# A change to a kernel

A Trainium2 kernel in raw Bass. Each change is traced through the code before it is run; then its result is given, and at the end why.

## The inputs

From the reference program:

~~~python
D_MODEL = 1024
BATCH = 1
SEQ = 128
DEPTH = 2
DEC_BATCH = 1
DEC_SEQ = 512
PAST_LEN = 128
GRID_W = 64
CONV_WIDTH = 256
NA_HEADS = 4
NA_HEAD_DIM = 64
NA_WIDTH = NA_HEADS * NA_HEAD_DIM
NA_KH = 8
NA_KW = 16
MLA_HEADS = 4
MLA_Q_LORA = 256
MLA_KV_LORA = 128
MLA_NOPE_DIM = 64
MLA_ROPE_DIM = 32
MLA_V_DIM = 64
MLA_WIDTH = MLA_HEADS * MLA_V_DIM
FN_GROUPS = 4
FN_GROUP_DIM = 64
FN_WIDTH = FN_GROUPS * FN_GROUP_DIM
MIX_WIDTH = CONV_WIDTH + NA_WIDTH + MLA_WIDTH + FN_WIDTH
PROJ_SIZES = (CONV_WIDTH, CONV_WIDTH, CONV_WIDTH, NA_WIDTH, NA_WIDTH, NA_WIDTH, MLA_Q_LORA, MLA_KV_LORA, MLA_ROPE_DIM, FN_WIDTH)
PROJ_WIDTH = sum(PROJ_SIZES)
N_EXPERTS = 16
N_EXPERT_GROUPS = 4
EXPERTS_PER_GROUP = N_EXPERTS // N_EXPERT_GROUPS
TOP_K = 2
EXPERT_FF = 256
ROPE_THETA = 10000.0
Q_BLOCK = 128
EPS = 1e-6
NEG_INF = -1e30
kernel_name = 'hybrid_flow_conv_na_mla_fnet_moe_step'
~~~

The reference program's inputs, by name, type and shape:

~~~text
x_prompt: float32 [1, 128, 1024]
x_sample: float32 [1, 512, 1024]
cache_na_k: float32 [1, 2, 4, 128, 64]
cache_na_v: float32 [1, 2, 4, 128, 64]
cache_mla_ckv: float32 [1, 2, 128, 128]
cache_mla_krope: float32 [1, 2, 128, 32]
c: float32 [1, 1024]
c_ctx: float32 [1024]
w_ada: float32 [2, 1024, 6144]
b_ada: float32 [2, 6144]
norm1: float32 [2, 1024]
norm2: float32 [2, 1024]
w_in: float32 [2, 1024, 2208]
conv_w: float32 [2, 3, 256]
na_rpb: float32 [2, 4, 15, 31]
mla_gq: float32 [2, 256]
mla_wq_up: float32 [2, 256, 384]
mla_gkv: float32 [2, 128]
mla_wkv_up: float32 [2, 128, 512]
w_fn: float32 [2, 256, 256]
w_out: float32 [2, 1024, 1024]
w_router: float32 [1024, 16]
b_router: float32 [16]
w1: float32 [2, 16, 1024, 256]
w3: float32 [2, 16, 1024, 256]
w2: float32 [2, 16, 256, 1024]
norm_f: float32 [1024]
~~~

## The kernel

This version passes the check below. Parts that the changes do not touch are left out, as marked.

~~~python
from contextlib import ExitStack
import numpy as np
import concourse.bass as bass
from concourse import mybir
F32 = mybir.dt.float32
I32 = mybir.dt.int32
ALU = mybir.AluOpType
ACT = mybir.ActivationFunctionType
AX = mybir.AxisListType
P = 128
DEPTH = 2
D = 1024
# ... lines 13 to 15 left out
N_TOK = N_LAT + N_CTX
GRID_W = 64
GRID_H = N_LAT // GRID_W
TL = N_LAT // P
TT = N_TOK // P
HEADS = 4
HD = 64
# ... lines 23 to 25 left out
QK = HD + ROPE
NE = 16
FF = 256
# ... lines 29 to 35 stand in the diff
RING = 6
WIN = [0, 64, 192, 256]
# ... lines 38 to 46 left out
        self.sem, self.per_layer = sem, per_layer
    def at(self, layer, n):
        return layer * self.per_layer + n
# ... lines 50 to 52 left out
        self.copies, self.where, self.copied_at, self.cursor, self.count = {}, {}, {}, 0, 0
# ... lines 54 to 56 left out
    def add(self, key, banks=1, drains=1, at=None):
        key = (self.layer, key)
        if at is None:
            if banks == 2 and self.cursor % 2:
                self.cursor += 1
            b = self.cursor % 8
            self.cursor += banks
        else:
            b = at % 8
        waits = {}
        for c in range(b, b + banks):
            if self.last[c] is not None:
                sem, value = self.last[c]
                waits[sem] = max(waits.get(sem, 0), value)
        self.freed[b] += drains
        self.copies[key] = drains
        for c in range(b, b + banks):
            self.last[c] = (b, self.freed[b])
        self.count += 1
        self.where[key] = (self.count, b, banks, waits)
        self.copied_at[key] = self.freed[b]
# ... lines 78 to 101 left out
def psum_plan():
    plan = PsumPlan()
# ... lines 104 to 107 left out
def layer_plan(plan):
# ... lines 109 to 116 left out
    base = plan.cursor + plan.cursor % 2
    turn = [0]
    def other(key, banks=1, drains=1):
        turn[0] += turn[0] % 2 if banks == 2 else 0
        plan.add(key, banks, drains, at=base + 4 + turn[0] % 4)
# ... lines 122 to 144 left out
    for step in range(len(UNITS) + OUT_LEAD):
# ... lines 146 to 155 left out
        if step in MOD2T_STEPS:
            plan.add(("mod2T", MOD2T_STEPS.index(step)))
    plan.cursor += plan.cursor % 2
    first = plan.cursor
    for key, banks, drains, at in OUT_PLAN:
        plan.add(key, banks, drains, first + at)
    if plan.layer + 1 < DEPTH:
        plan.add(("ada", plan.layer + 1), at=first + 4)
# ... lines 164 to 169 stand in the diff
        if step % 2 == 0:
# ... lines 171 to 179 left out
MOD2T_STEPS = [15, 29]
# ... lines 181 to 187 stand in the diff
PRODUCT_BANK = {"p1": 0, "p6": 1, "p7": 2, "p5": 3}
# ... lines 189 to 201 left out
COMBINE_AT = [6, 2, 4, 6, 2]
X13 = [1, 3]
X2 = [0, 5]
AHEAD = KD
def mixer_kernel(nc, A, O):
    plan = psum_plan()
    ctx = ExitStack()
    with ctx:
# ... lines 210 to 215 left out
        def view(at, *shape, parts=P, p0=0):
            n = int(np.prod(shape))
            v = arena[p0:p0 + parts, at:at + n]
            if len(shape) == 2:
                return v.rearrange("p (a b) -> p a b", a=shape[0])
            if len(shape) == 3:
                return v.rearrange("p (a b c) -> p a b c", a=shape[0], b=shape[1])
            return v
# ... lines 224 to 233 left out
        h2 = view(at_h, TT, D)
# ... lines 235 to 237 left out
        xT = view(at_y, KD, N_TOK)
# ... lines 239 to 243 left out
        ident = view(cut(P), P)
        before = view(cut(P), P)
        ones = view(cut(P), P)
# ... lines 247 to 257 left out
        r_rel2 = view(cut(2 * TT), 2, TT)
        r_rel = r_rel2.rearrange("p a t -> p (a t)")
        r_first_row = view(cut(2 * TT), 2, TT)
# ... lines 261 to 274 left out
        gates = view(cut(2 * TT), 2, TT)
        at_a = cut(HEADS * 768 + 2 * N_TOK)
# ... lines 277 to 284 left out
        hs = view(at_b, 2, D)
# ... lines 286 to 320 left out
        first = [view(at_ring + k * SLOT, SLOT) for k in range(RING)] + ahead[3:5]
# ... lines 322 to 339 left out
        c_raw = view(at_g, KD, 2)
# ... lines 341 to 346 stand in the diff
        def rcut(*shape):
            r_at[0] += int(np.prod(shape))
            return view(r_at[0] - int(np.prod(shape)), *shape)
        r_z = rcut(TT, NE)
        r_s = rcut(TT, NE)
        r_sb = rcut(TT, NE)
        r_best = rcut(2, TT * 4)
        r_mx = rcut(TT * 4)
        r_g = rcut(TT, 4)
        r_gt = rcut(TT, 4)
        r_gm = rcut(TT)
        r_m = rcut(TT, NE)
        r_t = rcut(2, TT, NE)
        r_sel = rcut(2, TT, NE)
        r_mask = rcut(TT, NE)
# ... lines 362 to 367 stand in the diff
        back_i = ints("back_i", 2 * TT)
# ... lines 369 to 373 left out
        x_d = nc.dram_tensor("x_rows", (N_TOK, D), F32, kind="Internal").ap()
# ... lines 375 to 382 stand in the diff
            return ctx.enter_context(nc.semaphore(name))
        def per_layer(name, n):
            return Signal(sem(name), n)
        psum_full = sem("psum_full")
# ... lines 387 to 418 left out
        head_squares, head_eps, head_root, head_rows = (sem(f"head_{n}") for n in ("squares", "eps", "root", "rows"))
        head_columns, head_copied = sem("head_columns"), sem("head_copied")
        root_q, root_kv, root_mixed = (per_layer(n, TT) for n in ("root_q", "root_kv", "root_mixed"))
        eps_added = sem("eps_added")
        q_zeroed = per_layer("q_zeroed", 1)
        slots_zeroed = per_layer("slots_zeroed", 16)
        v_shifted = per_layer("v_shifted", 32)
        kv_squares = per_layer("kv_squares", 2 * TT)
        ckv_raw = per_layer("ckv_raw", TT)
        ckv_ready = per_layer("ckv_ready", TT)
# ... lines 429 to 449 left out
        h2_ready = per_layer("h2_ready", TL)
        h2_shifted = per_layer("h2_shifted", 1)
        bias_summed = per_layer("bias_summed", 1)
        logits_ready = per_layer("logits_ready", 2)
        rexp_ready = per_layer("rexp_ready", 2)
# ... lines 455 to 467 stand in the diff
        cond_step = sem("cond_step")
# ... lines 469 to 472 left out
        hs_first = [sem(f"hs_first{b}") for b in range(2)]
        hsT_full = sem("hsT_full")
# ... lines 475 to 490 left out
        def wait(eng, sem, value):
            eng.wait_ge(sem, value)
            if eng is nc.gpsimd or eng is nc.sync:
                eng.sem_inc(passed, 1)
        def acquire(pe, l, key):
            _, b, banks, waits = plan.where[l, key]
            for s, value in waits.items():
                pe.wait_ge(psum_copied[s], value)
            return ps[:, b * BANK:(b + banks) * BANK]
# ... lines 500 to 502 left out
        def place(l, key):
            _, b, banks, _ = plan.where[l, key]
            return ps[:, b * BANK:(b + banks) * BANK]
        def filled(eng, l, key):
            n, b, banks, _ = plan.where[l, key]
            wait(eng, psum_full, n)
            return ps[:, b * BANK:(b + banks) * BANK]
        copies = {}
        def bank_of(l, key):
            copies[l, key] = copies.get((l, key), 0) + 1
            return psum_copied[plan.where[l, key][1]]
        def copied(eng, l, *keys):
            need = {}
            for key in keys:
                _, b, _, _ = plan.where[l, key]
                need[b] = max(need.get(b, 0), plan.copied_at[l, key])
            for b, value in need.items():
                wait(eng, psum_copied[b], value)
            if eng is nc.tensor:
                eng.sem_inc(passed, 1)
# ... lines 523 to 537 left out
        def _(sp):
# ... lines 539 to 546 left out
            done = sp.alloc_register("experts_loaded")
            turns = sp.alloc_register("turns_loaded")
# ... lines 549 to 552 left out
            for l in range(DEPTH):
# ... lines 554 to 618 left out
                def load_up(e, b, ahead):
                    wait(sp, up_full, sp.snap(done, min_val=0, max_val=160) + ahead + 1)
                    for half in range(2):
                        load_up_half(e, b, half)
                def load_down(e, b, ahead):
                    wait(sp, dn_full, sp.snap(done, min_val=0, max_val=160) + ahead + 1)
                    sp.dma_start(ring(X2[b], 2, D), A["w2"][bass.ds(l, 1), bass.ds(e, 1), :, :]
                                 .rearrange("a b (k p) n -> p (a b k) n", p=P)).then_inc(x2_in[b], 16)
                def expert_rounds():
                    wait(sp, up_full, sp.snap(done, min_val=0, max_val=160) + 1)
                    for half in range(2):
                        wait(sp, wo_used.sem, wo_used.at(l, half + 1))
                        load_up_half(0, 0, half)
                    used(sp, l, NCH - 1)
# ... lines 633 to 639 stand in the diff
                    load_down(1, 1, 1)
                    wait(sp, routed.sem, routed.at(l, 1))
                    n_rounds = sp.value_load(rounds_i[0:1, 0:1], min_val=1, max_val=5)
                    sp.reg_add(turns, turns, n_rounds)
# ... lines 644 to 650 left out
                    with sp.Fori(1, n_rounds * (NE // 2) - 1):
# ... lines 652 to 657 left out
                        sp.reg_add(done, done, 2)
                    rest_of_pair()
                    load_down(NE - 1, 1, 1)
                    sp.reg_add(done, done, 2)
                expert_rounds()
            for t in range(TT):
# ... lines 664 to 669 stand in the diff
            pool.memset(w_r, 0.0).then_inc(setup_done, 1)
# ... lines 671 to 675 left out
            done = pool.alloc_register("experts_done_pool")
            turns = pool.alloc_register("turns_done_pool")
            pool.reg_mov(done, 0)
            pool.reg_mov(turns, 0)
            def inverse_root(n, i, t, root):
                pool.tensor_scalar(stat[:, i, t:t + 1], stat[:, i, t:t + 1], EPS, None, ALU.add).then_inc(eps_added, 1)
                pool.wait_ge(eps_added, n)
                pool.sem_inc(passed, 1)
                pool.tensor_tensor(rstd[:, i, t:t + 1], stat[:, i, t:t + 1], minus_half, ALU.pow).then_inc(root, 1)
            def head_inverse_root(n, t):
                wait(pool, head_squares, n)
# ... lines 687 to 689 left out
            def modulation_inputs(l):
                pool.dma_start(b_ada[l], A["b_ada_q"][l:l + 1].rearrange("a j (g n) -> (a j) g n", n=512)[:, 0, :]
                               .unsqueeze(1).broadcast_to((4, 32, 512))).then_inc(ada_in.sem, 16)
# ... lines 693 to 698 left out
            for l in range(DEPTH):
                ada_bias = A["b_ada_q"][bass.ds(l, 1)].rearrange("a j (g n) -> (a j) g n", n=512)
                wait(pool, x_done, pool.snap(turns, min_val=0, max_val=10) * TT + (TT + 1))
                def row(a, lo, n, parts):
                    return a[bass.ds(l, 1), lo:lo + n].broadcast_to((parts, n))
                for r in range(GRID_H):
# ... lines 705 to 710 stand in the diff
                pool.dma_start(w_fn, A["w_fn"][bass.ds(l, 1)].rearrange("a (k p) n -> p (a k) n", p=P)).then_inc(small_in.sem, 16)
                pool.dma_start(wq_up, A["mla_wq_up"][bass.ds(l, 1)].rearrange("a (k p) n -> p (a k) n", p=P)).then_inc(small_in.sem, 16)
                pool.dma_start(wkv_up, A["mla_wkv_up"][bass.ds(l, 1)].rearrange("a p n -> (a p) n")).then_inc(small_in.sem, 16)
                pool.dma_start(ckvT[:, 512:640], A["ckv_t"][bass.ds(l, 1)].rearrange("a p n -> (a p) n")).then_inc(small_in.sem, 16)
                if l == 0:
# ... lines 716 to 718 left out
                    pool.dma_start(y_d[NE * P:NE * P + P, :], zeros).then_inc(spare_zeroed, 16)
                wait(pool, tab_in.sem, tab_in.at(l, 16 * GRID_H))
                for kind in range(3):
                    first = OFF0 + 15 - 8 * kind
# ... lines 723 to 738 left out
                pool.memset(view(at_d, D), 0.0).then_inc(q_zeroed.sem, 1)
                wait(pool, q_zeroed.sem, q_zeroed.at(l, 1))
                pool.dma_start(h_d.rearrange("(e r p) d -> p r e d", e=NE, r=ROUNDS)[:, 0],
                               view(at_d, D).unsqueeze(1).broadcast_to((P, NE, D))).then_inc(slots_zeroed.sem, 16)
                pool.dma_start(k_n[:, :, 512:640], A["nk_t"][bass.ds(l, 1)].rearrange("a p k n -> (a p) k n")).then_inc(kv_cache_in.sem, 16)
                pool.dma_start(v_n[:, 5, :], A["nv_t"][bass.ds(l, 1)].rearrange("a p n -> (a p) n")).then_inc(kv_cache_in.sem, 16)
# ... lines 745 to 752 left out
                for h in range(HEADS):
                    pool.dma_start(k_m[64:96, h, 512:640], A["krope_t"][bass.ds(l, 1)].rearrange("a p n -> (a p) n")).then_inc(krope_in.sem, 16)
# ... lines 755 to 760 left out
                for n, (dst, src) in enumerate([(O["nk"], k_n[:, :, 640:768]), (O["nv"], v_n[:, 4, :]),
                                                (O["ckv"], ckv_n[:, TL, :]), (O["kr"], kr[:, TL, :])]):
                    dst = dst[bass.ds(l, 1)]
                    dst = dst.rearrange("a p k n -> (a p) k n") if n == 0 else dst.rearrange("a p n -> (a p) n")
                    pool.dma_start(dst, src).then_inc(caches_out.sem, 16)
                pool.dma_start(n2q[0:64, :], A["norm2"][bass.ds(l, 1)].rearrange("a (j n) -> (a j) n", j=2)
                               .unsqueeze(1).broadcast_to((2, 32, 512))).then_inc(n2q_in.sem, 16)
                def mod_row(g, half, c):
                    return mod_d.rearrange("(j c) g n -> c g j n", c=2)[c, g, 2 * half:2 * half + 2, :]\
                        .unsqueeze(0).broadcast_to((P, 2, 512))
                for u, (kind, h, t) in enumerate(UNITS[:SMALL]):
# ... lines 772 to 786 left out
                def shift(t):
# ... lines 788 to 790 left out
                    pool.tensor_tensor(h2[:, t, :], h2[:, t, :], rows[:, 2, t // TL, :], ALU.add).then_inc(h2_ready.sem, 1)
                def scatter(t):
                    for a in range(2):
                        pool.indirect_dma_start(
                            out=h_d, out_offset=bass.IndirectOffsetOnAxis(ap=pos_i[:, a * TT + t:a * TT + t + 1], axis=0),
                            in_=h2[:, t, :], in_offset=None).then_inc(scattered.sem, 16)
# ... lines 797 to 800 left out
                    modulation_inputs(l + 1)
                mixed_root(TL)
                wait(pool, placed.sem, placed.at(l, 1))
                wait(pool, slots_zeroed.sem, slots_zeroed.at(l, 16))
                wait(pool, h2_ready.sem, h2_ready.at(l, TL))
                for t in range(TL):
                    scatter(t)
                wait(pool, placed.sem, placed.at(l, 2))
                wait(pool, h2_shifted.sem, h2_shifted.at(l, 1))
                scatter(TL)
                wait(pool, routed.sem, routed.at(l, 1))
                wait(pool, scattered.sem, scattered.at(l, 16 * 2 * TT))
                def rounds():
                    n_rounds = pool.value_load(rounds_i[0:1, 0:1], min_val=1, max_val=5)
                    with pool.Fori(0, n_rounds) as r:
                        base = pool.snap(done, min_val=0, max_val=160)
                        def load(e, b):
                            wait(pool, hs_in[b], base * 7 + (e - b) * 8 - 16)
                            wait(pool, hsT_full, base + e + 1)
                            pool.dma_start(hs[:, b, :], slots_in(e, r)).then_inc(hs_in[b], 16)
# ... lines 821 to 830 left out
                        wait(pool, back_ready, pool.snap(turns, min_val=0, max_val=10) + 1)
# ... lines 832 to 843 left out
        def _(pe):
            mm, tr = pe.matmul, pe.transpose
            for s in (hsT_full, up_full, dn_full):
                pe.sem_inc(s, CREDIT)
# ... lines 848 to 853 stand in the diff
            pe.reg_mov(done, 0)
            pe.reg_mov(turns, 0)
            def both(out, lhsT, rhs_of, k, n):
                mm(out[:, 0:N_LAT], lhsT, rhs_of[:, 0:N_LAT], start=(k == 0), stop=(k == n - 1))
                return mm(out[:, N_LAT:N_TOK], lhsT, rhs_of[:, N_LAT:N_TOK], start=(k == 0), stop=(k == n - 1))
            for l in range(DEPTH):
                def modulation(out, g, ks):
# ... lines 861 to 865 left out
                    ins.then_inc(psum_full, 1)
                if l == 0:
# ... lines 868 to 876 left out
                    pe.sem_inc(psum_full, 1)
# ... lines 878 to 917 left out
                for c in range(4):
# ... lines 919 to 921 left out
                    for i in range(2):
                        k = 2 * c + i
                        mm(out[:, 0:416], hT[:, k, 0:P], w_n[c][:, i, 0:416], start=(k == 0), stop=(k == KD - 1),
                           skip_group_check=True)
                        ins = mm(out[:, 512:1024], hT[:, k, 0:P], w_n[c][:, i, 416:928], start=(k == 0), stop=(k == KD - 1),
                                 skip_group_check=True)
# ... lines 928 to 933 left out
                def product(key, i, lhs, rhs, first, last):
                    out = place(l, (key, i))
                    for k in range(4):
                        ins = mm(out[:, 0:HALF], lhs[:, k, :], rhs[:, k, :], start=(first and k == 0), stop=(last and k == 3),
                                 skip_group_check=True)
# ... lines 939 to 1119 left out
                for step in range(len(UNITS) + OUT_LEAD):
                    if step < PAIRED and step % 2 == 0:
                        scores_of_pair(step)
                    for what, u in steps_at(step):
# ... lines 1124 to 1145 left out
                        else:
# ... lines 1147 to 1160 left out
                            for i, (pt, v, c) in enumerate(steps):
                                hh = 2 * p + i % 2
                                lo = 64 * (i % 2)
                                ins = mm(out[lo:lo + 64, 0:width], by_head(v, hh), pt, start=(c == 0), stop=(c == n - 1),
                                         skip_group_check=True)
# ... lines 1166 to 1188 left out
                def mixed_output(t, ks):
                    out = place(l, ("out", t))
                    for k in ks:
                        for n in range(2):
                            ins = mm(out[:, n * 512:(n + 1) * 512], yT[:, k, t * P:(t + 1) * P],
                                     w[k // 2][:, k % 2, n * 512:(n + 1) * 512], start=(k == 0), stop=(k == KD - 1),
                                     skip_group_check=True)
# ... lines 1196 to 1204 left out
                def logits_rows(g):
                    copied(pe, l, ("rl", g))
                    out = acquire(pe, l, ("rT", g))
                    lo, hi = GROUPS[g]
# ... lines 1209 to 1231 left out
                logits(acquire(pe, l, ("rl", 0)), 0, 0, N_LAT).then_inc(psum_full, 1)
# ... lines 1233 to 1252 left out
                mm(out[:, 0:64], before, masks_of[:, 0:64], start=True, stop=False, skip_group_check=True)
                for t in range(TL - 1):
                    ins = mm(out[:, (t + 1) * NE:64], ones, masks_of[:, 0:48 - t * NE], start=False, stop=(t == TL - 2),
                             skip_group_check=True)
# ... lines 1257 to 1285 stand in the diff
                    tokens_of(base, e, b)
                def tokens_of(base, e, b):
                    pe.wait_ge(hsT_ready, base * 2 + e * 2)
                    for k in range(KD):
                        ins = tr(ps[:, k * P:(k + 1) * P], hs[:, b, k * P:(k + 1) * P], ident)
                    ins.then_inc(hsT_full, 1)
# ... lines 1292 to 1304 left out
                def down(base, e, b):
# ... lines 1306 to 1309 left out
                    w = ring(X2[b], 2, D)
                    out = ps[:, (4 + 2 * b) * BANK:(6 + 2 * b) * BANK]
                    for n in range(2):
                        for f in range(2):
                            ins = mm(out[:, n * 512:(n + 1) * 512], hidT[:, f, :], w[:, f, n * 512:(n + 1) * 512],
                                     start=(f == 0), stop=(f == 1))
# ... lines 1316 to 1321 stand in the diff
                    for a, y_a in enumerate((y_1st[t], y_2nd[:, t, :])):
                        for n in range(2):
                            ins = mm(ps[:, lo + n * BANK:lo + (n + 1) * BANK], gate_diag[:, a * TT + t, :],
                                     y_a[:, n * BANK:(n + 1) * BANK], start=(a == 0), stop=(a == 1), skip_group_check=True)
# ... lines 1326 to 1332 stand in the diff
                        base = pe.snap(done, min_val=0, max_val=160)
# ... lines 1334 to 1340 stand in the diff
                                hidden(base, 2 * i + b, b)
# ... lines 1342 to 1357 left out
        def _(act):
            act.dma_start(ident, A["c_ident"]).then_inc(ident_in, 16)
# ... lines 1360 to 1365 left out
            act.activation(c_exp, c_raw, ACT.Exp, scale=-1.0).then_inc(cond_exp, 1)
            done = act.alloc_register("experts_done_act")
            turns = act.alloc_register("turns_done_act")
# ... lines 1369 to 1374 left out
            def first_columns(l, n):
                act.wait_ge(head_columns, n)
                out = place(l, ("hT", 0))
                for k in range(4, KD):
                    ins = act.activation(hT[:, k, 0:P], out[:, k * P:(k + 1) * P], ACT.Identity,
                                         scale=mod_a[:, 0, k:k + 1], bias=mod_s[:, 0, k:k + 1])
# ... lines 1381 to 1385 left out
            for l in range(DEPTH):
# ... lines 1387 to 1391 left out
                def columns(t):
                    out = filled(act, l, ("hT", t))
                    c = t // TL
                    for k in range(4, KD):
                        ins = act.activation(hT[:, k, t * P:(t + 1) * P], out[:, k * P:(k + 1) * P], ACT.Identity,
                                             scale=mod_a[:, c, k:k + 1], bias=mod_s[:, c, k:k + 1])
# ... lines 1398 to 1492 left out
                for step in range(len(UNITS) + LEAD):
                    if step < len(UNITS):
# ... lines 1495 to 1502 left out
                        else:
                            act.wait_ge(max_ready.sem, max_ready.at(l, u + 1))
                            act.activation(pr, out[:, 0:WIDTH[kind]], ACT.Exp, bias=negmax[:, u % 4:u % 4 + 1],
                                           scale=(HD if kind == "nac" else QK) ** -0.5,
                                           accum_out=rowsum[:, u % 4:u % 4 + 1]).then_inc(bank_of(l, ("S", u)), 1)
                    if step >= LEAD:
# ... lines 1509 to 1521 left out
                        act.activation(dst, src, ACT.Copy).then_inc(bank_of(l, ("T", u)), 1)
# ... lines 1523 to 1527 left out
                def mixed_columns(t):
                    out = filled(act, l, ("xT", t))
                    act.activation(xT[:, 4:8, t * P:(t + 1) * P], out[:, 512:1024].rearrange("p (k n) -> p k n", k=4),
                                   ACT.Copy).then_inc(bank_of(l, ("xT", t)), 1)
                def logits_copy(g):
                    lo, hi = GROUPS[g]
                    out = filled(act, l, ("rl", g))
                    act.activation(r_log[:, lo * P:hi * P], out[:, 0:(hi - lo) * P], ACT.Copy).then_inc(bank_of(l, ("rl", g)), 1)
                def logits_exp(g):
                    lo, hi = GROUPS[g]
                    act.wait_ge(logits_ready.sem, logits_ready.at(l, g + 1))
                    act.activation(r_s[:, lo:hi, :], r_z[:, lo:hi, :], ACT.Exp, scale=-1.0).then_inc(rexp_ready.sem, 1)
# ... lines 1540 to 1546 left out
                mixed_columns(3)
                logits_copy(0)
# ... lines 1549 to 1556 stand in the diff
                    act.activation(hsT[b][:, 4:8, :], ps[:, 512:1024].rearrange("p (a b) -> p a b", a=4), ACT.Copy)\
                        .then_inc(hsT_ready, 1)
                def hidden_back(base, e, b):
                    act.wait_ge(hidT_full, base + e + 1)
                    act.wait_ge(dn_full, base + e + CREDIT)
                    act.activation(hidT, ps[:, (2 + b) * BANK:(2 + b) * BANK + FF].rearrange("p (a b) -> p a b", a=2),
                                   ACT.Copy).then_inc(hidT_ready, 1)
# ... lines 1564 to 1568 left out
                def output(base, e, b):
# ... lines 1570 to 1572 left out
                    act.activation(ys[:, b, 512:1024], ps[:, lo + 512:lo + 1024], ACT.Copy).then_inc(ys_high, 1)
                    act.wait_ge(ys_high, base + e + 1 + CREDIT)
                    act.wait_ge(ys_low, base + e + 1 + CREDIT)
                    act.dma_start(slots_out(e), ys[:, b, :]).then_inc(ys_out[b], 16)
                def rounds():
# ... lines 1578 to 1608 stand in the diff
                        hidden_back(base, NE - 1, 1)
                        output(base, NE - 1, 1)
                        turn = act.snap(turns, min_val=0, max_val=10)
                        def updated(t):
                            act.wait_ge(x_done, turn * TT + (TT + t + 2))
                            head_square(turn * TT + (TT + t), t)
                        def normalised(t):
                            act.wait_ge(head_root, turn * TT + (TT + t + 1))
                            act.activation(xn[:, t, :], x[:, t, :], ACT.Copy, scale=rstd[:, 0, t:t + 1]).then_inc(head_rows, 1)
# ... lines 1618 to 1636 left out
        def _(dve):
# ... lines 1638 to 1647 left out
            done = dve.alloc_register("experts_done_dve")
            turns = dve.alloc_register("turns_done_dve")
# ... lines 1650 to 1668 left out
            for l in range(DEPTH):
                def link(ins):
                    links[0] += 1
                    ins.then_inc(dve_chain.sem, 1)
                    dve.wait_ge(dve_chain.sem, links[0])
# ... lines 1674 to 2012 left out
                def scores(g):
                    lo, hi = GROUPS[g]
# ... lines 2015 to 2017 left out
                    dve.tensor_reduce(z, out[:, :, 0:NE, :], AX.X, ALU.add).then_inc(bank_of(l, ("rT", g)), 1)
# ... lines 2019 to 2022 left out
                def choose(g):
                    lo, hi = GROUPS[g]
# ... lines 2025 to 2035 left out
                    first, second = by_group(r_sel[:, 0, lo:hi, :]), by_group(r_sel[:, 1, lo:hi, :])
                    best, after, mx = r_best[:, 0, 4 * lo:4 * hi], r_best[:, 1, 4 * lo:4 * hi], r_mx[:, 4 * lo:4 * hi]
                    total, turn, top = r_g[:, lo:hi, :], r_gt[:, lo:hi, :], r_gm[:, lo:hi]
# ... lines 2039 to 2061 left out
                    V(r_mask[:, lo:hi, :], r_sel[:, 0, lo:hi, :], r_sel[:, 1, lo:hi, :], ALU.add).then_inc(mask_ready.sem, 1)
                def first_rows(g):
                    lo, hi = GROUPS[g]
# ... lines 2065 to 2068 left out
                def positions(g):
                    lo, hi = GROUPS[g]
                    n = hi - lo
                    both = r_t[:, :, lo:hi, :]
                    rank = filled(dve, l, ("rank", g))[:, 0:n * NE].rearrange("p (t e) -> p t e", t=n)
                    link(V(both, r_sel[:, :, lo:hi, :], rank.unsqueeze(1).broadcast_to((P, 2, n, NE)), ALU.mult))
# ... lines 2075 to 2080 stand in the diff
                        mixed_columns(t - 1)
                    scaled(t)
                    if t == 0:
                        dve.tensor_copy(bias2.rearrange("p c e -> p (c e)"), filled(dve, l, "bias")[:, 0:2 * NE])\
                            .then_inc(bank_of(l, "bias"), 1)
# ... lines 2086 to 2095 left out
                dve.sem_inc(bank_of(l, ("rank", 0)), 1)
                dve.wait_ge(mask_ready.sem, mask_ready.at(l, 1))
                link(dve.tensor_reduce(r_prev[:, 0, :], r_mask[:, 0:TL, :].rearrange("p t e -> p e t"), AX.X, ALU.add))
# ... lines 2099 to 2110 stand in the diff
                link(V(r_t, r_sel, r_s.unsqueeze(1).broadcast_to((P, 2, TT, NE)), ALU.mult))
# ... lines 2112 to 2114 left out
                V(gates, r_w, r_gm.unsqueeze(1).broadcast_to((P, 2, TT)), ALU.mult)
                link(dve.tensor_scalar(r_n[:, 1:5], limits, r_n[:, 0:1], None, ALU.is_lt))
                link(dve.tensor_reduce(r_n[:, 5:6], r_n[:, 1:5], AX.X, ALU.add))
                dve.tensor_scalar(rounds_i[:, 0:1], r_n[:, 5:6], 1.0, None, ALU.add).then_inc(routed.sem, 1)
# ... lines 2119 to 2124 stand in the diff
                    dve.tensor_copy(hsT[b][:, 0:4, :], ps[:, 0:512].rearrange("p (a b) -> p a b", a=4)).then_inc(hsT_ready, 1)
                def hidden(base, e, b):
# ... lines 2127 to 2142 left out
                def rows_of_round(turn):
                    dve.tensor_scalar(r_in, r_rel, float(P), None, ALU.is_lt).then_inc(back_chain, 1)
                    dve.scalar_tensor_tensor(out=r_at_row, in0=r_first_row.rearrange("p a t -> p (a t)"), scalar=float(P) / N_TOK,
                                             in1=r_rel, op0=ALU.mult, op1=ALU.add).then_inc(back_chain, 1)
                    dve.wait_ge(back_chain, turn * 5 + 2)
                    dve.scalar_tensor_tensor(out=r_in, in0=r_rel, scalar=0.0, in1=r_in,
                                             op0=ALU.is_ge, op1=ALU.mult).then_inc(back_chain, 1)
                    dve.wait_ge(back_chain, turn * 5 + 3)
                    dve.scalar_tensor_tensor(out=r_at_row, in0=r_at_row, scalar=spare_row, in1=r_in,
                                             op0=ALU.subtract, op1=ALU.mult).then_inc(back_chain, 1)
                    dve.tensor_scalar(r_rel, r_rel, float(P), None, ALU.subtract).then_inc(back_chain, 1)
                    dve.wait_ge(back_chain, turn * 5 + 5)
                    dve.tensor_scalar(back_i[:, :], r_at_row, spare_row, None, ALU.add).then_inc(back_ready, 1)
                def rounds():
                    n_rounds = dve.value_load(rounds_i[0:1, 0:1], min_val=1, max_val=5)
# ... lines 2158 to 2169 stand in the diff
                            step(2 * i + 1, 1)
# ... lines 2171 to 2174 left out
                        dve.wait_ge(gate2_in, turn * 32 + 32)
                        def update(t):
                            y_t = y_2nd[:, t, :]
                            lo = combine_at(l, t)
                            dve.wait_ge(combine_full, turn * TT + (t + 1))
                            V(y_t, ps[:, lo:lo + D], rows[:, 0, t // TL, :], ALU.mult).then_inc(combine_read, 1)
                            dve.wait_ge(combine_read, turn * TT + (CREDIT + t + 1))
# ... lines 2182 to 2184 left out
                        if l + 1 < DEPTH:
# ... lines 2186 to 2189 left out
                            dve.sem_inc(y_final, TT)
# ... lines 2191 to 2255 left out
    at = {"b": 0, "c": 256, "u": 512, "q": 768, "k": 1024}
# ... lines 2257 to 2294 left out
~~~

## The check

Each version is built for the chip and then run in the instruction-level simulator with its race detector on. The run must end, and the outputs must be finite and agree with the reference within bounds. A version can fail by a data race, a semaphore race, a deadlock, NaN or inf, wrong values, a read of memory that it has not written, or a refusal by the build. The simulator fills memory that was never written with NaN and refuses most reads of bytes that still belong to an earlier tile. The race detector takes semaphore waits and drains, with what follows from them, as order. Queue order serves between TensorE's matmuls and transposes, except in the row-tile case below; on another engine it does not order a compute instruction's write after an earlier compute instruction's read, whatever the distance. It also counts as data races, when nothing orders them, two engines on one PSUM bank and 32-partition quadrant, reads included; two matmuls from different row tiles of one tiling mode into one bank and quadrant; and two Pool instructions in which different Q7 cores both read or both write the same 16 partitions, the cores being counted from each operand's start partition. A wait on an engine's compute instruction covers its earlier compute instructions. Most reads of SBUF or PSUM bytes last written under another tensor's name are refused, padding included.

## Change 1, to the kernel above

~~~diff
--- before.py
+++ after.py
@@ -29,7 +29,7 @@
 EPS = 1e-6
 MASKED = -1e30
 CREDIT = 2
-DVE_CHAIN = 144
+DVE_CHAIN = 146
 ROUNDS = N_TOK // P
 BANK = 512
 SLOT = 2048
@@ -164,6 +164,7 @@
     plan.add(("rank", 1), at=first + 6)
     if plan.layer + 1 < DEPTH:
         plan.add(("modT", plan.layer + 1), at=first + 5)
+    plan.add("tokens0", 2, 2, at=first)
 def steps_at(step):
     out = []
     if step < PAIRED:
@@ -181,7 +182,7 @@
 GROUPS = [(0, TL), (TL, TT)]
 OUT_PLAN = [(("out", 0), 2, 1, 0), ("bias", 1, 1, 7), (("out", 1), 2, 1, 2), (("xT", 0), 2, 2, 4), (("out", 2), 2, 1, 0),
             (("xT", 1), 2, 2, 4), (("xT", 2), 2, 2, 4), (("out", 3), 2, 1, 2), (("xT", 3), 2, 2, 4), (("rl", 0), 1, 1, 6),
-            (("rT", 0), 1, 1, 7), (("out", 4), 2, 1, 0), (("rank", 0), 1, 1, 6), (("xT", 4), 2, 2, 2), (("rl", 1), 1, 1, 7),
+            (("rT", 0), 1, 1, 7), (("out", 4), 2, 1, 0), (("rank", 0), 1, 1, 6), (("xT", 4), 2, 2, 2), ("count", 1, 1, 5), (("rl", 1), 1, 1, 7),
             (("rT", 1), 1, 1, 7)]
 PROJ_T = ["c0", "c1", "u0", "u1", "b0", "b1", "q0", "q1", "k0", "k1"]
 HALF = N_TOK // 2
@@ -341,6 +342,8 @@
         c_exp = view(at_g + 2 * KD, KD, 2)
         zeros = view(at_g + D, D)
         normf_row = view(at_a, D)
+        pick = view(at_a + D, TT, P)
+        counted = view(at_a + D + TT * P, P)
         y_1st = [view(at_d + 2 * D + t * D, D) for t in range(TL)] + [view(at_a + SLOT, D)]
         gate_diag = view(at_a + SLOT + D, 2 * TT, P)
         r_at = [at_g + 2 * D]
@@ -362,6 +365,8 @@
         r_prev = rcut(2, NE)
         r_w = rcut(2, TT)
         r_n = rcut(8)
+        r_pos = rcut(2, TT)
+        r_low = rcut(TT)
         assert r_at[0] <= at_g + HEADS * 3 * 256, r_at[0] - at_g
         assert top[0] <= ARENA, top[0]
         pos_i = ints("pos_i", 2 * TT)
@@ -375,8 +380,7 @@
         h_d = nc.dram_tensor("expert_in", (NE * N_TOK, D), F32, kind="Internal").ap()
         y_d = nc.dram_tensor("expert_out", (NE * P + P, D), F32, kind="Internal").ap()
         def slots_in(e, r):
-            return h_d.rearrange("(e r p) d -> e r p d", e=NE, r=ROUNDS)[bass.ds(e, 1), bass.ds(r, 1)]\
-                .rearrange("a b p d -> (a b p) d")
+            return h_d.rearrange("(n p) d -> n p d", p=P)[bass.ds(e * ROUNDS + r, 1)].rearrange("a p d -> (a p) d")
         def slots_out(e):
             return y_d[0:NE * P, :].rearrange("(e p) d -> e p d", e=NE)[bass.ds(e, 1)].rearrange("a p d -> (a p) d")
         def sem(name):
@@ -455,13 +459,15 @@
         mask_ready = per_layer("mask_ready", 2)
         prev_ready = per_layer("prev_ready", 1)
         placed = per_layer("placed", 2)
+        pos_ready = per_layer("pos_ready", 2)
         wo_used = per_layer("wo_used", 2)
+        picked = per_layer("picked", 2)
         spare_zeroed = sem("spare_zeroed")
         back_ready = sem("back_ready")
         routed = per_layer("routed", 1)
         scattered = per_layer("scattered", 16 * 2 * TT)
         yg_in = [sem(f"yg_in{t}") for t in range(TT)]
-        diag_ready = per_layer("diag_ready", 1)
+        diag_ready = sem("diag_ready")
         combine_full = sem("combine_full")
         combine_read = sem("combine_read")
         x_done = sem("x_done")
@@ -633,7 +639,6 @@
                     if l + 1 < DEPTH:
                         wait(sp, ahead_used.sem, ahead_used.at(l, 1))
                     load_down(0, 0, 0)
-                    wait(sp, hs_first[0], sp.snap(done, min_val=0, max_val=160) + 16)
                     if l + 1 < DEPTH:
                         wait(sp, ahead_used.sem, ahead_used.at(l, 2))
                     load_up(1, 1, 1)
@@ -664,6 +669,7 @@
                 wait(sp, y_final, sp.snap(turns, min_val=2, max_val=10) * TT + (t + 1))
                 sp.dma_start(O["y"][t * P:(t + 1) * P, :], h2[:, t, :]).then_inc(y_out, 16)
             wait(sp, y_out, 16 * TT)
+            wait(sp, hs_first[0], sp.snap(turns, min_val=2, max_val=10) * 16 + 16)
             wait(sp, caches_out.sem, caches_out.at(DEPTH, 0))
         @block.gpsimd
         def _(pool):
@@ -705,6 +711,7 @@
                     pool.dma_start(tab[:, r, OFF0:OFF0 + N_DC, :],
                                    A["rpb_t"][bass.ds(l, 1), :, :, GRID_H - 1 - r:2 * GRID_H - 1 - r]
                                    .rearrange("a h c k -> (a h) c k")).then_inc(tab_in.sem, 16)
+                wait(pool, hs_first[0], pool.snap(turns, min_val=0, max_val=10) * 16 + 16)
                 pool.dma_start(masks, A["c_masks"]).then_inc(bias_in.sem, 16)
                 pool.dma_start(gq, A["gq_c"][bass.ds(l, 1)].rearrange("a p k -> (a p) k")).then_inc(small_in.sem, 16)
                 pool.dma_start(gkv, row(A["mla_gkv"], 0, P, P)).then_inc(small_in.sem, 16)
@@ -848,6 +855,7 @@
             pe.sem_inc(ys_low, CREDIT)
             pe.sem_inc(combine_read, CREDIT)
             pe.sem_inc(ys_high, CREDIT)
+            pe.sem_inc(hs_first[0], 16)
             pe.wait_ge(cond_ready, 1)
             done = pe.alloc_register("experts_done_pe")
             turns = pe.alloc_register("turns_done_pe")
@@ -1257,29 +1265,51 @@
                 ins.then_inc(psum_full, 1)
                 mixed_columns(TL)
                 modulation_ahead(3)
+                mm(acquire(pe, l, "count")[:, 0:P], ones, before, start=True, stop=True).then_inc(psum_full, 1)
                 copied(pe, l, ("xT", TL))
                 logits(acquire(pe, l, ("rl", 1)), 1, TL * P, N_TOK).then_inc(psum_full, 1)
                 logits_rows(1)
                 out = acquire(pe, l, ("rank", 1))
                 pe.wait_ge(prev_ready.sem, prev_ready.at(l, 1))
                 mm(out[:, 0:32], ones, r_prev.rearrange("p a b -> p (a b)"), start=True, stop=False, skip_group_check=True)
+                def pick_tokens(t):
+                    out = place(l, "tokens0")
+                    pe.wait_ge(picked.sem, picked.at(l, 1 + t // TL))
+                    if t < TL:
+                        pe.wait_ge(h2_ready.sem, h2_ready.at(l, t + 1))
+                    else:
+                        pe.wait_ge(h2_shifted.sem, h2_shifted.at(l, 1))
+                    for n in range(2):
+                        ins = mm(out[:, n * 512:(n + 1) * 512], pick[:, t, :], h2[:, t, n * 512:(n + 1) * 512],
+                                 start=(t == 0), stop=(t == TL), skip_group_check=True)
+                    return ins
                 modulation_ahead(4, 0, 5, 6, 7)
                 if l + 1 < DEPTH:
                     pe.wait_ge(ahead_used.sem, ahead_used.at(l, KD))
                     pe.sem_inc(psum_full, 1)
+                else:
+                    acquire(pe, l, "tokens0")
+                    for t in range(3):
+                        pick_tokens(t)
                 pe.wait_ge(mask_ready.sem, mask_ready.at(l, 2))
                 mm(out[:, 0:16], before, masks_of[:, 64:80], start=False, stop=False, skip_group_check=True)
                 mm(out[:, 16:32], ones, masks_of[:, 64:80], start=False, stop=True, skip_group_check=True).then_inc(psum_full, 1)
                 if l + 1 < DEPTH:
+                    acquire(pe, l, "tokens0")
+                    for t in range(3):
+                        pick_tokens(t)
                     copied(pe, l, ("ada", l + 1))
                     out = acquire(pe, l, ("modT", l + 1))
                     for i in range(4):
                         ins = tr(out[:, i * P:(i + 1) * P], mods[l + 1][:, i * P:(i + 1) * P], ident)
                     ins.then_inc(psum_full, 1)
+                pick_tokens(3)
+                pick_tokens(4).then_inc(psum_full, 1)
                 for b in range(8):
                     pe.wait_ge(psum_copied[b], plan.freed_by[l][b])
-                def first_tokens(base, e):
+                def first_tokens(base, turn, e):
                     pe.wait_ge(hs_first[e], base + 16)
+                    pe.wait_ge(head_squares, turn * TT + TT)
                     tokens_of(base, e, e)
                 def tokens(base, e, b):
                     pe.wait_ge(hs_in[b], base * 7 + (e - b) * 8)
@@ -1316,6 +1346,7 @@
                     ins.then_inc(dn_full, 1)
                 def combine(base, turn, t):
                     pe.wait_ge(yg_in[t], base * 2 + 32)
+                    pe.wait_ge(diag_ready, turn + 1)
                     if t >= 3:
                         pe.wait_ge(combine_read, turn * TT + (CREDIT + t - 2))
                     lo = combine_at(l, t)
@@ -1326,7 +1357,6 @@
                     ins.then_inc(combine_full, 1)
                 def rounds():
                     pe.wait_ge(routed.sem, routed.at(l, 1))
-                    pe.wait_ge(diag_ready.sem, diag_ready.at(l, 1))
                     pe.sem_inc(passed, 1)
                     n_rounds = pe.value_load(rounds_i[0:1, 0:1], min_val=1, max_val=5)
                     with pe.Fori(0, n_rounds):
@@ -1334,7 +1364,7 @@
                         turn = pe.snap(turns, min_val=0, max_val=10)
                         pe.wait_ge(combine_read, turn * TT + CREDIT)
                         for e in range(2):
-                            first_tokens(base, e)
+                            first_tokens(base, turn, e)
                             up(base, e, e)
                         with pe.Fori(0, NE // 2 - 1) as i:
                             for b in range(2):
@@ -1549,8 +1579,11 @@
                 logits_exp(0)
                 mixed_square(4)
                 mixed_columns(4)
+                act.activation(counted, filled(act, l, "count")[:, 0:P], ACT.Copy).then_inc(bank_of(l, "count"), 1)
                 logits_copy(1)
                 logits_exp(1)
+                act.activation(hs[:, 0, 512:1024], filled(act, l, "tokens0")[:, 512:1024], ACT.Copy)\
+                    .then_inc(bank_of(l, "tokens0"), 1)
                 def tokens(base, e, b):
                     act.wait_ge(hsT_full, base + e + 1 + CREDIT)
                     act.wait_ge(up_full, base + e - 1 + CREDIT)
@@ -1578,31 +1611,30 @@
                     act.wait_ge(routed.sem, routed.at(l, 1))
                     if l + 1 < DEPTH:
                         act.wait_ge(ahead_used.sem, ahead_used.at(l, KD))
-                    for a in range(2):
-                        for t in range(TT):
-                            ins = act.activation(gate_diag[:, a * TT + t, :], ident, ACT.Copy, scale=gates[:, a, t:t + 1])
-                    ins.then_inc(diag_ready.sem, 1)
                     act.sem_inc(passed, 1)
                     n_rounds = act.value_load(rounds_i[0:1, 0:1], min_val=1, max_val=5)
                     with act.Fori(0, n_rounds) as r:
                         base = act.snap(done, min_val=0, max_val=160)
-                        act.wait_ge(scattered.sem, scattered.at(l, 16 * 2 * TT))
                         act.wait_ge(head_squares, act.snap(turns, min_val=0, max_val=10) * TT + TT)
-                        for e in range(2):
-                            act.wait_ge(hs_first[e], base)
-                            act.wait_ge(hsT_full, base + e + 1)
-                            act.dma_start(hs[:, e, :], slots_in(e, r)).then_inc(hs_first[e], 16)
                         def step(e, b):
                             hidden(base, e, b)
                             hidden_back(base, e - 1, 1 - b)
                             tokens(base, e + 1, 1 - b)
                             output(base, e - 1, 1 - b)
                         tokens(base, 0, 0)
+                        act.wait_ge(scattered.sem, scattered.at(l, 16 * 2 * TT))
+                        act.wait_ge(hs_first[1], base)
+                        act.dma_start(hs[:, 1, :], slots_in(1, r)).then_inc(hs_first[1], 16)
+                        for a in range(2):
+                            for t in range(TT):
+                                ins = act.activation(gate_diag[:, a * TT + t, :], ident, ACT.Copy, scale=gates[:, a, t:t + 1])
+                        ins.then_inc(diag_ready, 1)
                         hidden(base, 0, 0)
                         tokens(base, 1, 1)
                         with act.Fori(0, NE // 2 - 1) as i:
                             step(2 * i + 1, 1)
                             step(2 * i + 2, 0)
+                        act.dma_start(hs[:, 0, :], slots_in(0, r + 1)).then_inc(hs_first[0], 16)
                         hidden(base, NE - 1, 1)
                         hidden_back(base, NE - 2, 0)
                         output(base, NE - 2, 0)
@@ -2075,6 +2107,15 @@
                     link(dve.tensor_reduce(r_rel2[:, :, lo:hi], both, AX.X, ALU.add))
                     V(pos_i.rearrange("p (a t) -> p a t", a=2)[:, :, lo:hi], r_rel2[:, :, lo:hi], r_first_row[:, :, lo:hi],
                       ALU.add).then_inc(placed.sem, 1)
+                    V(r_pos[:, :, lo:hi], r_rel2[:, :, lo:hi], r_first_row[:, :, lo:hi], ALU.add).then_inc(pos_ready.sem, 1)
+                def pick_rows(g):
+                    lo, hi = GROUPS[g]
+                    n = hi - lo
+                    dve.wait_ge(pos_ready.sem, pos_ready.at(l, g + 1))
+                    link(V(r_low[:, lo:hi], r_pos[:, 0, lo:hi], r_pos[:, 1, lo:hi], ALU.min))
+                    copied(dve, l, "count")
+                    V(pick[:, lo:hi, :], counted.unsqueeze(1).broadcast_to((P, n, P)),
+                      r_low[:, lo:hi].unsqueeze(2).broadcast_to((P, n, P)), ALU.is_equal).then_inc(picked.sem, 1)
                 for t in range(3):
                     mixed(t)
                     if t:
@@ -2099,12 +2140,14 @@
                 dve.tensor_copy(r_prev[:, 1, :], r_prev[:, 0, :]).then_inc(prev_ready.sem, 1)
                 mixed_columns(4)
                 scaled(4)
+                pick_rows(0)
                 dve.wait_ge(h2_scaled.sem, h2_scaled.at(l, TT))
                 scores(1)
                 choose(1)
                 first_rows(1)
                 V(h2[:, TL, :], h2[:, TL, :], rows[:, 2, 1, :], ALU.add).then_inc(h2_shifted.sem, 1)
                 positions(1)
+                pick_rows(1)
                 total = filled(dve, l, ("rank", 1))[:, NE:2 * NE]
                 dve.tensor_reduce(r_n[:, 0:1], total, AX.X, ALU.max).then_inc(bank_of(l, ("rank", 1)), 1)
                 copied(dve, l, ("rank", 1))
@@ -2119,6 +2162,7 @@
                 if l + 1 < DEPTH:
                     modulation_rows(l, l + 1)
                     modulation_columns(l, l + 1)
+                dve.tensor_copy(hs[:, 0, 0:512], filled(dve, l, "tokens0")[:, 0:512]).then_inc(bank_of(l, "tokens0"), 1)
                 def tokens(base, e, b):
                     dve.wait_ge(hsT_full, base + e + 1 + CREDIT)
                     dve.wait_ge(up_full, base + e - 1 + CREDIT)
@@ -2158,12 +2202,12 @@
                     with dve.Fori(0, n_rounds):
                         base = dve.snap(done, min_val=0, max_val=160)
                         turn = dve.snap(turns, min_val=0, max_val=10)
-                        rows_of_round(turn)
                         def step(e, b):
                             tokens(base, e + 1, 1 - b)
                             hidden(base, e, b)
                             output(base, e - 1, 1 - b)
                         tokens(base, 0, 0)
+                        rows_of_round(turn)
                         tokens(base, 1, 1)
                         hidden(base, 0, 0)
                         with dve.Fori(0, NE // 2 - 1) as i:
~~~

### Trace

1. The hunks in order:
- DVE_CHAIN goes from 144 to 146.
- The plan gains "tokens0" (banks first, first+1; two drains) and "count" (first+5).
- New views are pick, counted, r_pos and r_low.
- slots_in is flattened to one block index.
- Semaphores pos_ready and picked are new, and diag_ready becomes global.
- SP loses one hs_first[0] wait and gains a final one. Pool gains a wait on it per layer. PE gives it 16.
- PE adds the count matmul, pick_tokens, a head_squares wait and a diag_ready wait in combine.
- ACT adds the counted copy and the high half of hs[:, 0]. It moves gate_diag and the hs[:, 1] load, and prefetches hs[:, 0] at the end of a round.
- DVE adds r_pos, pick_rows and the low half of hs[:, 0]. It moves rows_of_round.

2. Chain count. Each pick_rows has one `link(`, and it is called for g = 0 and 1. That adds 2 per layer, so 144 + 2 = 146. The other new V calls do not use link.

3. Does psum_full number the new tiles as PE issues them? The plan has xT4, count, rl1, rT1, ada, rank1, modT, tokens0. PE issues mixed_columns(TL), count, logits 1, logits_rows 1, the ada `sem_inc`, rank1, modT, then the increment on pick_tokens(4). In layer 1 ada and modT drop out, and the order still agrees.

4. Banks. Count sits on first+5, last covered by xT3, whose two drains acquire awaits. modT later takes first+5 after count's copy. tokens0 takes first and first+1, last out4. The open rank1 group is at first+6, so its partial sum is not cleared by tokens0's start. Inside pick_tokens, `out` is local, so rank1 keeps its own `out`. At the end ACT reads columns 512:1024 and DVE 0:512, which are different banks, and the two drains match.

5. Space. at_a holds 4*768 + 1280 = 4352. normf_row is 0..1024, pick 1024..1664, counted 1664..1792, y_1st[4] 2048..3072, gate_diag 3072..4352. No two of these overlap. In the router scratch the printed cuts sum to 240+40+20+20+20+5+80+160+160+80+32+10+8 = 875, plus 15 = 890, under the 1024 that lie past 2*D. Older users of at_a lie in omitted lines. Attention results have passed through PE, ACT and DVE by this point.

6. Are the picked values right? Taking before[k, m] as 1 for k < m, as its use for ranks implies, ones.T @ before gives m in every partition. r_pos is first_row plus rank; expert 0 would own rows 0..639 and others start at 640 or later. The min over the two choices gives expert 0's row where it was chosen. Equality with m in 0..127 gives a one-hot column per filled slot, and empty slots become zero. out[m, d] sums pick[k, m]*h2[k, d] over five token tiles: start at t=0, stop at t=4. This equals the old zeroed-and-scattered block.

7. Can the new waits form a cycle? DVE's pick_rows(0) needs pos_ready 1 and the counted copy. ACT copies count after its mixed_columns(4), which needs PE's xT4; DVE's own mixed_columns(4) precedes pick_rows(0). PE's first three picks need picked 1 and h2_ready 3, both reachable before mask_ready 2. DVE then does choose(1), positions(1) on rank1, and pick_rows(1), which release tokens 3 and 4. modT is issued before those two, and DVE reads modT before tokens0. No cycle shows.

8. hs_first[0] values. PE gives 16, so turn 0 needs 16 and passes. Each round ends with +16: turn 1 needs 32 and has 32. Pool's layer wait turns*16+16 covers the last prefetch before layer-later writes; SP's final wait covers the last one. Before rounds PE waits for freed_by on all banks, and those drains sit on the very instructions that write hs[:, 0].

9. Is the prefetch ordered after the readers of hs[:, 0]? It follows step(13, 1) and step(14, 0). In step(13, 1), tokens(14) waits hsT_full for base+15+CREDIT, so the transposes of expert 14 are done. Expert 15 uses hs[:, 1]. The hs[:, 1] load at the round's top follows tokens(0), whose hsT_full wait exceeds the dropped base+2. This closes.

10. head_squares. Formerly the hs DMA carried that order to PE; now first_tokens waits on it directly at turn*TT+TT. ACT retains its own wait. The scratch of head_square is in omitted lines. If it lay in hs[:, 0] the prefetch would collide with it; nothing printed puts it there.

11. gate_diag is rewritten each round with the same values. ACT's head_squares wait follows the previous round's updates, which follow the combines that read it. Combine waits diag_ready turn+1, one increment per round. DVE's rows_of_round after tokens(0) still feeds back_ready, on which Pool waits only after its loads.

12. SP's removed wait. It also paced load_up(1, 1, 1) into slots 3 and 4. `used(sp, l, NCH - 1)` and ahead_used remain before it, so the earlier weights are consumed.

13. What does the prefetch read? slots_in(0, r+1) with r=4 is block 5, inside the 80 blocks. With one round it is block 1, rows 128..255 of expert 0. The zeroing DMA covers only `[:, 0]`, round 0, and scatter fills only taken rows. So the copy can move never-written DRAM, NaN in the simulator, into hs[:, 0].

14. Does that content get used? After the last round nothing transposes it: the next layer overwrites hs[:, 0] from tokens0, ordered through Pool's wait. In a real second round the earlier kernel loaded the same unfilled rows. The harm would come only if the plain copy itself is refused; the Trainium skill does not say.

15. Weighing. Ordering, counts, banks and values close on the printed lines. The riskiest access is the end-of-round prefetch: expert 14's hsT_full wait closes its order, and Pool's hs_first[0] wait closes its leftovers. The copy of unwritten rows remains the main doubt, with hidden aliases of hs behind it. The forecast is a pass, with moderate confidence.

Verdict before the run: it passes the check (chance of passing: 60 in 100).

### Result

The version produced NaN or inf.

~~~text
NonfiniteError: expert_in has 131072 nan elements, 100%
~~~

## Trying a fix

Step 13 found it: the 131072 NaN elements of `expert_in` are one 128 by 1024 block, wholly unwritten, as `slots_in(0, r + 1)` reads in the last round. Blocks 1 to 4 of expert 0 must be written before the scatter; block 5 already is.

~~~diff
--- before.py
+++ after.py
@@ -464,4 +464,5 @@
         picked = per_layer("picked", 2)
         spare_zeroed = sem("spare_zeroed")
+        blocks_zeroed = sem("blocks_zeroed")
         back_ready = sem("back_ready")
         routed = per_layer("routed", 1)
@@ -746,4 +747,8 @@
                 pool.memset(view(at_d, D), 0.0).then_inc(q_zeroed.sem, 1)
                 wait(pool, q_zeroed.sem, q_zeroed.at(l, 1))
+                if l == 0:
+                    pool.dma_start(h_d[P:ROUNDS * P, :].rearrange("(r p) d -> p r d", p=P),
+                                   view(at_d, D).unsqueeze(1).broadcast_to((P, ROUNDS - 1, D))).then_inc(blocks_zeroed, 16)
+                    wait(pool, blocks_zeroed, 16)
                 pool.dma_start(h_d.rearrange("(e r p) d -> p r e d", e=NE, r=ROUNDS)[:, 0],
                                view(at_d, D).unsqueeze(1).broadcast_to((P, NE, D))).then_inc(slots_zeroed.sem, 16)
~~~

Every block the prefetch can name is then finite, in both layers, since later scatters only replace rows. Pool waits for the new DMA before it issues the old zeroing, so whoever waits on `slots_zeroed` before reusing the source at `at_d` is ordered after both, and no count moves. One semaphore is added, whose total rests partly on left-out lines. The end of the round and layer 1 may not have run yet, so a hidden race there is the main risk. Chance of passing: 77 in 100.

The patched version passed the check.

The run confirms that the prefetch's source is now written and shows no second fault under this check; the patched version was not run on a chip. The patch cures the fault. "no count moves" misses `passed`, which `wait` raises by one. The two zeroing DMAs lose their overlap in layer 0, and the surplus load stays, with one round a load of zeros that nothing uses. Rounds after the first would still load unwritten blocks of experts 1 to 15, in Pool's and ACT's loads.

## Why change 1 failed

The rule that decides is the check's own: a plain DMA's read of float memory that the version has not written fails, whether or not the bytes are used later.

Before the change, `slots_in(e, r)` stopped at r = 0, the block that the zeroing DMA writes. There is one round, since the earlier kernel passed: 2 * 640 assignments over 16 experts average 80, so not every expert can have tokens in its block 1, and a second round would have loaded a wholly unwritten one.

The trace in hindsight. Step 13 had the fault. Step 14 then asked whether the bytes were used later and, with "The harm would come only if the plain copy itself is refused", left open a point that was settled. The stated check already names a read of unwritten memory as a failure in itself, so no skill page was needed.

Step 14 also leaned on "In a real second round the earlier kernel loaded the same unfilled rows". That is no precedent, since the passing kernel ran no second round under this check, while the new prefetch reaches block 1 in the first round, unconditionally. Step 15 called this the main doubt and still forecast a pass.

Step 7 has a false clause that does not bear on the failure: `pick_tokens(3)` waits for `picked.at(l, 1)` and `h2_ready.at(l, 4)`, so `pick_rows(1)` releases only tile 4.

The deciding counts of steps 2, 5 and 9 hold: 146 links, 890 of 1024 scratch elements, and expert 14's `hsT_full` wait at base+17.

To carry over. When a load is turned into a prefetch of the next round, work out its index on the last trip and name who wrote that source; under this check an unwritten source fails even if the copied bytes are never used.
